# Transformer layer with gated delta-rule heads, top-k attention and gated merge

A Trainium2 kernel in Tile, and a series of changes to it. Each change is traced through the code, then its result is given.

The kernel first builds the normalised and modulated activations in `start`, then streams weight blocks through `load`, `split`, `half` and an epilogue per block, with the head, attention and gate work spawned as generator tasks between matmuls. In `start`, 128 chunks of `w_ada` are loaded into slots of the tag `ada`, split into F32R parts `hi` and `lo`, and multiplied by `c4` into the PSUM bank `acc[w]`. Meanwhile the rows in `xs` are squared, normalised, transposed by `feature`, and turned into `hh` and `hl` by the closures `f1`, `f2` and `f3`, which the list `after` runs in later iterations. Tiles of one tag share `bufs` slots, and a tile's first write waits until every reader of the slot's former tile has finished. Data dependencies between engines are tracked per tile and turned into semaphore waits, while the times kept in `Plan` only choose the order in which tasks are issued.

## The inputs

The reference program's inputs, by name, type and shape:

~~~text
x_prompt: float32 [1, 512, 2048]
x_sample: float32 [1, 64, 2048]
c_prompt: float32 [1, 2048]
c_sample: float32 [1, 2048]
cache_k: float32 [1, 1, 1024, 2, 128]
cache_v: float32 [1, 1, 1024, 2, 128]
cache_idx_k: float32 [1, 1, 1024, 64]
state_gdn: float32 [1, 1, 16, 128, 128]
state_conv: float32 [1, 1, 3, 6144]
norm_w: float32 [1, 2048]
w_ada: float32 [1, 2048, 6144]
b_ada: float32 [1, 6144]
w_in: float32 [1, 2048, 18032]
w_conv: float32 [1, 4, 6144]
a_log: float32 [1, 16]
dt_bias: float32 [1, 16]
gdn_norm_w: float32 [1, 128]
w_branch_a: float32 [1, 2048, 2048]
w_branch_b: float32 [1, 2048, 2048]
w_out: float32 [1, 2048, 2048]
rel_bias: float32 [32, 16]
final_norm_w: float32 [2048]
~~~

## The kernel

This version passes the check below. Parts that the changes do not touch are left out, as marked.

~~~python
import math
from contextlib import ExitStack
import concourse.bass as bass
import concourse.tile as tile
from concourse import mybir
F32 = mybir.dt.float32
F32R = mybir.dt.float32r
I32 = mybir.dt.int32
AF = mybir.ActivationFunctionType
ALU = mybir.AluOpType
AX = mybir.AxisListType
PSUM = bass.MemoryType.PSUM
DRAM = bass.MemoryType.DRAM
D = 2048
KO = 16
TP = 512
TS = 64
T = 576
TX = 579
PAST = 1024
NS = 1088
H = 16
EPS = 1e-6
NEG = -1e30
MARK = -3e38
O_QA, O_ZA, O_BA, O_QB, O_KB, O_VB, O_ZB, O_QI, O_KI, O_GA, O_GB = (
    0, 6144, 8192, 8224, 10272, 10528, 10784, 12832, 13856, 13936, 15984)
def coff(c):
    return 64 * c if c < 8 else 515
class Eng:
    def __init__(self, plan, eng, key):
        self.plan, self.eng, self.key = plan, eng, key
    def __getattr__(self, name):
        f = getattr(self.eng, name)
        def g(*a, **k):
            r = f(*a, **k)
            self.plan.account(self.key, name, a, k)
            return r
        return g
class Task:
    def __init__(self, gen):
        self.gen, self.due, self.done = gen, 0.0, False
class Plan:
    LAT = {"pe": 300, "dve": 350, "act": 350, "pool": 300}
    def __init__(self):
        self.t = {}
        self.ready, self.by = {}, {}
        self.pe = 0.0
        self.tasks = []
        self.stepping = False
        self.held, self.users, self.last, self.banks = {}, {}, {}, {}
    def account(self, key, name, a, k):
# ... lines 53 to 55 left out
        out = k.get("out", a[0] if a else aps[0])
        extra = k.get("accum_out")
        n = 1
        for x in aps:
            m = 1
            for s in x.shape[1:]:
                m *= s
            n = max(n, m)
        lat = self.LAT.get(key, 0)
        start = max(self.t.get(key, 0.0), self.pe,
                    max([0.0] + [self.ready.get(x.name, 0.0) - (lat - 100 if self.by.get(x.name) == key else 0)
                                 for x in aps if x is not out]))
        if name == "dma_start":
            by = 4 * n * out.shape[0]
            self.t[key] = start + 60
            end = start + 2500 + by / 250.0
        else:
# ... lines 73 to 78 left out
            else:
                c = 120 + (2.2 if name == "tensor_tensor" else 1.3) * n
            end = start + c
            self.t[key] = end
            end += lat
        self.ready[out.name], self.by[out.name] = max(end, self.ready.get(out.name, 0.0)), key
        for x in aps:
            self.last[x.name] = end
        if extra is not None:
            self.ready[extra.name], self.by[extra.name] = end, key
    def account_pe(self, out, ins, cost):
        start = max(self.pe, max(self.ready.get(x.name, 0.0) for x in ins))
        self.stalls = getattr(self, "stalls", 0.0) + start - self.pe
        self.pe = start + cost
        for x in ins:
            self.last[x.name] = self.pe
        self.ready[out.name], self.by[out.name] = self.pe + self.LAT["pe"], "pe"
    def spawn(self, gen):
        t = Task(gen)
        t.due = self.pe
        self.tasks.append(t)
        return t
    def step(self, t):
# ... lines 102 to 107 left out
        if c is None:
            t.due = self.pe
        elif isinstance(c, tuple):
            t.due = max(self.pe, self.t.get(c[0], 0.0)) + c[1]
        elif isinstance(c, (int, float)):
            t.due = self.pe + c
        else:
            t.due = max(self.ready.get(x.name, 0.0) for x in c)
    def tick(self):
        if self.stepping:
            return
        self.stepping = True
        for t in list(self.tasks):
            if t.due <= self.pe and not t.done:
                self.step(t)
        self.stepping = False
    def join(self, *ts):
        while any(not t.done for t in ts):
            due = min(t.due for t in self.tasks)
            if due > self.pe:
                self.pe = due
            self.tick()
    def bank(self, pool, key, n, name, count=1):
        while True:
            u = self.banks.setdefault(key, [])
            at = max([0.0] + [self.last.get(x, 0.0) for x in u[-n:][:count]]) if len(u) >= n else 0.0
            if at <= self.pe:
                break
            yield at - self.pe
        t = [pool.tile([128, 512], F32, tag=key, name=f"{name}_{x}") for x in range(count)]
        u += [x.name for x in t]
        return t[0] if count == 1 else t
    def take(self, key, n=1):
        while self.held.get(key, 0) >= n:
            yield 150
        self.held[key] = self.held.get(key, 0) + 1
    def drop(self, key):
        self.held[key] -= 1
    def room(self, key, n):
        u = self.users.setdefault(key, [])
        if len(u) >= n:
            self.join(u[-n])
    def use(self, key, task):
        self.users.setdefault(key, []).append(task)
        return task
    def wait(self, *ts):
        while not all(t.done for t in ts):
            yield 200
class Kern(Plan):
    def __init__(self, tc, ins, outs):
        super().__init__()
        self.tc, self.nc, self.i, self.o = tc, tc.nc, ins, outs
        nc = tc.nc
        self.V = Eng(self, nc.vector, "dve")
        self.A = Eng(self, nc.scalar, "act")
        self.G = Eng(self, nc.gpsimd, "pool")
        self.S = Eng(self, nc.sync, "sp")
    def mm(self, out, lhsT, rhs, start=True, stop=True, **k):
        self.nc.tensor.matmul(out, lhsT, rhs, start=start, stop=stop, **k)
        n = 1
        for s in rhs.shape[1:]:
# ... lines 169 to 172 left out
        if lhsT.dtype == F32R:
            c = max(107, n / 2.4 + 3)
        else:
            c = max(85, 4 * n / 2.4 + 5) if m > 64 else max(60, 2.3 * n / 2.4 + 10)
        self.account_pe(out, [lhsT, rhs], c)
    def T32(self, out, in_):
        k = in_.shape[0]
        self.nc.tensor.transpose(out, in_, self.ident[:k, :k])
        self.account_pe(out, [in_], 109 if k > 64 else 56)
    def rsqrt(self, pool, x, shape, tag):
        V = self.V
        v = pool.tile(shape, I32, tag=tag + "v", name=tag + "v")
        t = pool.tile(shape, F32, tag=tag + "t", name=tag + "t")
        V.tensor_scalar(v, x.bitcast(I32), 1, None, op0=ALU.logical_shift_right)
        V.tensor_scalar(v, v, -1.0, 1597463007.0, op0=ALU.mult, op1=ALU.add)
        y = v.bitcast(F32)
        for _ in range(3):
            V.tensor_tensor(t, y, y, op=ALU.mult)
            V.scalar_tensor_tensor(t, t, -0.5, x, op0=ALU.mult, op1=ALU.mult)
            V.scalar_tensor_tensor(y, t, 1.5, y, op0=ALU.add, op1=ALU.mult)
        return y
    def two(self, g, hi, lo):
        self.A.activation(hi, g, AF.Copy)
        self.V.tensor_tensor(lo, g, hi.bitcast(F32), op=ALU.subtract)
    def add(self, name, srcs, act, epi, pre=None):
        self.stream.append(dict(name=name, srcs=srcs, act=act, epi=epi, pre=pre))
    def win(self, name, c, epi, pre=None, n=128):
        self.add(name, [(self.i["w_in"][0], c, n)], lambda: self.h, epi, pre)
    def load(self, n):
        if n >= len(self.stream):
            return
        d = self.stream[n]
        m = d["m"] = sum(w for _, _, w in d["srcs"])
        raw = d["raw"] = self.wp.tile([128, 2048], F32, tag="wraw", name=f"wraw{n}")
        r3 = raw[:, :KO * m].rearrange("p (k m) -> p k m", m=m)
        at = 0
        for src, c, w in d["srcs"]:
            self.S.dma_start(r3[:, :, at:at + w], src[:, c:c + w].rearrange("(k p) m -> p k m", p=128))
            at += w
    def split(self, n, q, of=4):
# ... lines 213 to 215 left out
        if q == 0:
            d["hi"] = self.wp.tile([128, 2048], F32R, tag="whi", name=f"whi{n}")
            d["lo"] = self.wp.tile([128, 2048], F32R, tag="wlo", name=f"wlo{n}")
# ... lines 219 to 222 left out
    def half(self, n, s, ps, ks, hook=None):
        d = self.stream[n]
        m = d["m"]
        hi = d["hi"][:, :KO * m].rearrange("p (k m) -> p k m", m=m)
        lo = d["lo"][:, :KO * m].rearrange("p (k m) -> p k m", m=m)
        ah, al = d["act"]()
        sl = slice(288 * s, 288 * s + 288)
        i = 0
        for k in ks:
            for w, x in ((hi, ah), (hi, al), (lo, ah)):
                self.mm(ps[:m, :288], w[:, k, :], x[:, k, sl], start=k == 0 and i % 3 == 0, stop=k == KO - 1 and i % 3 == 2)
                i += 1
                if hook:
                    hook(i)
                self.tick()
    def run_tile(self, n):
# ... lines 239 to 241 left out
        def hook0(i):
            if i in (4, 14, 24, 34):
                self.split(n + 1, (i - 4) // 10)
        def hook1(i):
            if i == 10:
                self.load(n + 3)
        for s in range(2):
            ps = self.pm.tile([128, 512], F32, tag="mm", name=f"mm{n}_{s}")
            self.half(n, s, ps, range(KO), hook1 if s else hook0)
            d["epi"](ps, s)
    def consts(self, ctx):
        nc, tc, i = self.nc, self.tc, self.i
        cp = self.cp = ctx.enter_context(tc.tile_pool(name="cp", bufs=1))
        self.ident = cp.tile([128, 128], F32, name="ident")
        self.A.dma_start(self.ident, i["k_ident"])
        self.tri = cp.tile([128, 2, 128], F32, name="tri")
        self.mE = cp.tile([128, 2, 64], F32, name="mE")
        self.ones = cp.tile([128, 1], F32, name="ones")
        self.V.memset(self.ones, 1.0)
        self.pm = ctx.enter_context(tc.tile_pool(name="pm", bufs=3, space=PSUM))
        self.px = ctx.enter_context(tc.tile_pool(name="px", bufs=2, space=PSUM))
        self.pc = ctx.enter_context(tc.tile_pool(name="pc", bufs=2, space=PSUM))
        self.po = ctx.enter_context(tc.tile_pool(name="po", bufs=1, space=PSUM))
        self.dp = ctx.enter_context(tc.tile_pool(name="dp", bufs=1, space=DRAM))
# ... lines 266 to 274 left out
    def tr(self, name):
        return self.bank(self.px, "tr", 2, name)
    def tp(self, name):
        return self.bank(self.pc, "pc", 2, name)
    def now(self, gen):
        try:
            while True:
                c = next(gen)
                self.pe += c
        except StopIteration as e:
            return e.value
    def rows_load(self, pool, parts, name, q):
        n = sum(p.shape[0] for p in parts)
        r = pool.tile([n, 128], F32, name="rows" + name, bufs=1)
        at = 0
        for p in parts:
            q.dma_start(r[at:at + p.shape[0], :], p)
            at += p.shape[0]
        return r
    def rows_T(self, r, out, scale=None):
        n = r.shape[0]
        ps = self.now(self.tr("rowsps"))
        self.T32(ps[:, :n], r)
        if scale is None:
            self.V.tensor_copy(out, ps[:, :n])
        else:
            self.V.tensor_scalar(out, ps[:, :n], scale, None, op0=ALU.mult)
    def small_vectors(self, pool, rows):
        cp, V, A = self.cp, self.V, self.A
        ra, w0, w1, s0, s1 = rows
        v = cp.tile([128, 65], F32, name="veca")
        self.rows_T(ra, v)
        self.nw, self.bada, self.gnw = v[:, 0:16], v[:, 16:64], v[:, 64:65]
        self.cw = cp.tile([128, 4, 48], F32, name="cw")
# ... lines 309 to 311 left out
        self.cst = cp.tile([128, 3, 48], F32, name="cst")
# ... lines 313 to 315 left out
        self.newc = cp.tile([128, 6, 48], F32, name="newc")
    def c_vectors(self, pool, cr):
        V, A = self.V, self.A
        ct = pool.tile([32, 128], F32, name="ctanh", bufs=1)
        A.activation(ct, cr, AF.Tanh, scale=0.5)
        V.scalar_tensor_tensor(ct, ct, 1.0, cr, op0=ALU.add, op1=ALU.mult)
        V.tensor_scalar(ct, ct, 0.5, None, op0=ALU.mult)
        ps = self.now(self.tr("cps"))
        self.T32(ps[:, :32], ct)
        self.cs = self.cp.tile([128, KO, 2], F32, name="cs")
        V.tensor_copy(self.cs, ps[:, :32].rearrange("p (s k) -> p k s", s=2))
        c4 = pool.tile([128, KO, 4], F32R, name="c4", bufs=1)
        self.two(self.cs, c4[:, :, 0:2], c4[:, :, 2:4])
        return c4
    def start(self, ctx, hctx):
        nc, tc, i, A, V, G, S = self.nc, self.tc, self.i, self.A, self.V, self.G, self.S
        hp = hctx.enter_context(tc.tile_pool(name="hp", bufs=1))
        hh = hp.tile([128, KO, T], F32R, name="hh")
        hl = hp.tile([128, KO, T], F32R, name="hl")
        self.h = (hh, hl)
        self.wp = ctx.enter_context(tc.tile_pool(name="wp", bufs=2, side="right"))
        r = lambda a: a.rearrange("o (n p) -> (o n) p", p=128)
        with tc.tile_pool(name="x0", bufs=2, side="right", reuse_waits="tile") as xp:
            cr = self.rows_load(xp, [r(i["c_prompt"]), r(i["c_sample"])], "c", S)
            order = [(g, w, c) for g in range(4) for w in range(2) for c in range(KO)]
            raws = {}
            def load(n):
                if n < len(order):
                    g, w, c = order[n]
                    col = 2048 * w + 512 * g
                    raws[n] = xp.tile([128, 512], F32, tag="ada", name=f"wa{n}", bufs=6)
                    S.dma_start(raws[n], i["w_ada"][0, 128 * c:128 * c + 128, col:col + 512])
            for n in range(6):
                load(n)
            c4 = self.c_vectors(xp, cr)
            xs = []
            for t in range(5):
                n = 128 if t < 4 else 64
                x = xp.tile([128, D], F32, name=f"x{t}", bufs=1)
                src = i["x_prompt"][0, 128 * t:128 * t + 128, :] if t < 4 else i["x_sample"][0]
                xs.append((x, src, n))
            w = i["w_conv"].rearrange("o j (n p) -> (o j n) p", p=128)
            s = i["state_conv"].rearrange("l b j (n p) -> (l b j n) p", p=128)
            rows = [self.rows_load(xp, [r(i["norm_w"]), r(i["b_ada"]), i["gdn_norm_w"]], "a", A),
                    self.rows_load(xp, [w[0:96]], "w0", A), self.rows_load(xp, [w[96:192]], "w1", A),
                    self.rows_load(xp, [s[0:96]], "s0", A), self.rows_load(xp, [s[96:144]], "s1", A)]
            A.dma_start(self.tri, i["k_tri"])
            A.dma_start(self.mE, i["k_mask"])
            A.dma_start(self.diag, i["k_diag"])
            ss = xp.tile([128, 5], F32, name="ss", bufs=1)
            V.memset(ss, 1.0)
            s16 = xp.tile([128, 5, 16], F32, name="s16", bufs=1)
            fill, acc, mod = [], {}, {}
            def square(t, q):
                n = 128 if t < 4 else 64
                scr = xp.tile([128, T], F32, tag="ht", name=f"sq{t}{q}", bufs=3)
                a = xs[t][:n, 512 * q:512 * q + 512]
                if t % 2:
                    G.tensor_tensor(scr[:n, :512], a, a, op=ALU.mult)
                else:
                    A.activation(scr[:n, :512], a, AF.Square)
                V.tensor_reduce(s16[:n, t, 4 * q:4 * q + 4], scr[:n, :512].rearrange("p (a b) -> p a b", b=128), axis=AX.X, op=ALU.add)
            def norm():
                for t in range(5):
                    n = 128 if t < 4 else 64
                    V.tensor_reduce(ss[:n, t:t + 1], s16[:n, t, :], axis=AX.X, op=ALU.add)
                V.tensor_scalar(ss, ss, 1.0 / D, EPS, op0=ALU.mult, op1=ALU.add)
                rs = self.rsqrt(xp, ss, [128, 5], "rx")
                for t in range(5):
                    n = 128 if t < 4 else 64
                    V.tensor_scalar(xs[t][:n], xs[t][:n], rs[:n, t:t + 1], None, op0=ALU.mult)
            def fin(g, w):
                row = xp.tile([4, T], F32, tag="ht", name=f"row{g}{w}", bufs=3)
                V.tensor_copy(row[:, :512], acc[w][:4, :])
                def f():
                    ps = self.now(self.tr(f"adaT{g}{w}"))
                    for j in range(4):
                        self.T32(ps[:, 4 * j:4 * j + 4], row[:, 128 * j:128 * j + 128])
                    m = mod[g, w] = xp.tile([128, 4, 2], F32, tag=f"mod{w}", name=f"mod{g}{w}")
                    v = ps[:, 0:16].rearrange("p (a b) -> p a b", b=4)
                    b = self.bada[:, 16 * w + 4 * g:16 * w + 4 * g + 4]
                    V.tensor_tensor(m, v[:, :, 0:2], b.unsqueeze(2).to_broadcast([128, 4, 2]), op=ALU.add)
                    V.tensor_tensor(m, m, v[:, :, 2:4], op=ALU.add)
                    if w:
                        V.scalar_tensor_tensor(m, m, 1.0, self.nw[:, 4 * g:4 * g + 4].unsqueeze(2).to_broadcast([128, 4, 2]),
                                               op0=ALU.add, op1=ALU.mult)
                return f
            def feature(g, j):
                def f():
                    k = 4 * g + j
                    sh, a = mod[g, 0], mod[g, 1]
                    ps, ps2 = self.now(self.bank(self.px, "tr", 2, f"xT{k}", 2))
                    for t in range(4):
                        self.T32(ps[:, 128 * t:128 * t + 128], xs[t][:, 128 * k:128 * k + 128])
                    self.T32(ps2[:, :64], xs[4][:64, 128 * k:128 * k + 128])
                    def f1():
                        h = xp.tile([128, T], F32, tag="ht", name=f"h{k}", bufs=3)
                        V.tensor_scalar(h[:, :TP], ps, a[:, j, 0:1], sh[:, j, 0:1], op0=ALU.mult, op1=ALU.add)
                        V.tensor_scalar(h[:, TP:], ps2[:, :64], a[:, j, 1:2], sh[:, j, 1:2], op0=ALU.mult, op1=ALU.add)
                        def f2():
                            A.activation(hh[:, k, :], h, AF.Copy)
                            def f3():
                                V.tensor_tensor(hl[:, k, :], h, hh[:, k, :].bitcast(F32), op=ALU.subtract)
                                fill.extend(product(x, k) for x in range(4))
                            after.append((1, f3))
                        after.append((1, f2))
                    after.append((0, f1))
                return f
            def product(x, k):
                return lambda: self.half(x // 2, x % 2, pss[x], [k])
            pss = [self.pm.tile([128, 512], F32, tag="mm", name=f"mmp{x}") for x in range(3)]
            pss.append(self.po.tile([128, 512], F32, tag="po", name="mmp3"))
            todo = [(t, q) for t in range(5) for q in range(4)]
            late, todo_f, after, budget = [], [], [], 0
            def run_after():
                now = list(after)
                after.clear()
                for d, f in now:
                    if d:
                        after.append((d - 1, f))
                    else:
                        f()
            for n, (g, w, c) in enumerate(order):
                hi = xp.tile([128, 512], F32R, tag="adah", name=f"wah{n}", bufs=4)
                lo = xp.tile([128, 512], F32R, tag="adal", name=f"wal{n}", bufs=4)
                raw = raws.pop(n)
                if n % 8 == 7:
                    V.tensor_copy(hi, raw)
                else:
                    A.activation(hi, raw, AF.Copy)
                (G if n % 4 == 1 else V).tensor_tensor(lo, raw, hi.bitcast(F32), op=ALU.subtract)
                run_after()
                load(n + 6)
                if n % 4 == 0 and n < 20:
                    x, src, m = xs[n // 4]
                    S.dma_start(x[:m], src)
                    xs[n // 4] = x
                if todo and n >= 7 + 4 * todo[0][0]:
                    square(*todo.pop(0))
                if n == 10:
                    self.small_vectors(xp, rows)
                if n == 29:
                    norm()
                if n in (20, 26):
                    self.load((n - 20) // 6)
                if 32 <= n < 48 and n % 2 == 0:
                    self.split((n - 32) // 8, (n - 32) // 2 % 4)
                if n == 52:
                    self.load(2)
                if c == 0:
                    acc[w] = self.now(self.tp(f"ada{g}{w}"))
                for j, ww in enumerate((hi, lo)):
                    self.mm(acc[w][:4, :], c4[:, c, :], ww, start=c == 0 and j == 0, stop=c == KO - 1 and j == 1)
                budget = min(budget + 330, 760)
                while n >= 48 and budget > 0 and fill:
                    budget -= 380
                    fill.pop(0)()
                for f in late:
                    f()
                late = []
                if todo_f and n % 3 == 0:
                    todo_f.pop(0)()
                if c == KO - 1:
                    late.append(fin(g, w))
                    if w:
                        for j in range(4):
                            todo_f.append(feature(g, j))
            for f in late:
                f()
            n = 0
            while todo_f or after:
                run_after()
                if todo_f and n % 2 == 0:
                    todo_f.pop(0)()
                n += 1
            for f in fill:
                f()
        return pss
    def misc_epi(self, ps, s):
        sl = slice(288 * s, 288 * s + 288)
        if s == 0:
            self.mT = self.p1.tile([128, T], F32, name="mT", bufs=1)
        self.A.activation(self.mT[:112, sl], ps[:112, :288], AF.Copy)
        self.V.tensor_copy(self.kiT[64:128, sl], ps[:64, :288])
        if s == 1:
            self.misc_task = self.spawn(self.misc())
    def misc(self):
# ... lines 503 to 506 left out
        mt = p.tile([128, 5, 112], F32, name="mt", bufs=1)
        G.memset(mt[64:128, 4, :], 0.0)
        pt = yield from self.tr("mtp")
        for t in range(4):
            self.T32(pt[:, 112 * t:112 * t + 112], mT[:112, 128 * t:128 * t + 128])
        V.tensor_copy(mt[:, 0:4, :].rearrange("p a b -> p (a b)"), pt[:, :448])
        pt = yield from self.tr("mtp2")
        self.T32(pt[:64, :112], mT[:112, TP:T])
        V.tensor_copy(mt[:64, 4, :], pt[:64, :112])
        dtb = p.tile([128, 2, 16], F32, name="dtb", bufs=1)
# ... lines 517 to 530 left out
        ea = p.tile([128, 16], F32, name="ea", bufs=1)
        A.activation(ea, dtb[:, 1, :], AF.Exp)
        x = p.tile(sh, F32, name="sx", bufs=1)
        V.tensor_tensor(x, mt[:, :, 96:112], dtb[:, 0, :].unsqueeze(1).to_broadcast(sh), op=ALU.add)
        e = p.tile(sh, F32, name="se", bufs=1)
        nx = p.tile(sh, F32, name="snx", bufs=1)
# ... lines 537 to 541 left out
        u = p.tile(sh, F32, name="su", bufs=1)
        V.tensor_scalar(u, e, 1.0, None, op0=ALU.add)
        ln = p.tile(sh, F32, name="sln", bufs=1)
        yield [u]
        A.activation(ln, u, AF.Ln)
        z = p.tile(sh, F32, name="sz", bufs=1)
# ... lines 548 to 554 left out
        V.tensor_tensor(e, e, u, op=ALU.mult)
        V.scalar_tensor_tensor(x, x, 0.0, e, op0=ALU.max, op1=ALU.add)
        g = p.tile(sh, F32, name="g", bufs=1)
        V.scalar_tensor_tensor(g, x, -1.0, ea.unsqueeze(1).to_broadcast(sh), op0=ALU.mult, op1=ALU.mult)
        yield [g]
        gc = self.gc
        gl = p.tile(sh, F32, name="gl", bufs=1)
# ... lines 562 to 567 left out
        gr = p.tile([16, TX], F32, name="gr", bufs=1)
# ... lines 569 to 582 left out
    def cache_idx(self):
        i, p = self.i, self.p1
        c = p.tile([128, 8, 2, 64], F32, name="cik", bufs=1)
        src = i["cache_idx_k"].rearrange("l b (t p) c -> p (l b t) c", p=128)
        for s in range(2):
            self.S.dma_start(c[:, :, s, :], src)
        yield [c]
        for g in range(2):
            pt = yield from self.tr(f"cikp{g}")
            for t in range(4):
                self.T32(pt[:, 128 * t:128 * t + 128], c[:, 4 * g + t, :, :].rearrange("p a b -> p (a b)"))
            self.V.tensor_copy(self.kiT[:, T + 512 * g:T + 512 * g + 512], pt)
            yield None
    def kv_epi(self, which, n):
        def epi(ps, s):
            if s == 0:
                self.room("kvT", 2)
                self.kvT[which, n] = self.p1.tile([128, T], F32, tag="kvT", name=f"kvT{which}{n}")
            kT = self.kvT[which, n]
            self.A.activation(kT[:, 288 * s:288 * s + 288], ps[:, :288], AF.Copy)
            if s == 1:
                self.use("kvT", self.spawn(self.kv(which, n, kT)))
        return epi
    def kv(self, which, n, kT):
        o, p, V = self.o, self.p1, self.V
        yield from self.wait(*self.users["kvT"][:-1])
        if n == 0:
            self.tok[which] = p.tile([128, 5, 256], F32, tag="kvtok", name="tok" + which, bufs=1)
# ... lines 611 to 628 left out
    def qi_epi(self, m):
        def epi(ps, s):
            A, V, p = self.A, self.V, self.p1
            if s == 0:
                self.room("qi", 2)
                self.qi = p.tile([128, TP], F32, tag="qi", name=f"qi{m}")
                A.activation(self.qi[:, :288], ps[:, :288], AF.Copy)
            else:
                A.activation(self.qi[:, 288:], ps[:, :224], AF.Copy)
                qs = self.qss[m % 2]
                for b in range(2):
                    R = slice(64 * b, 64 * b + 64)
# ... lines 641 to 643 left out
    def score(self, m, qi, qs):
# ... lines 645 to 651 left out
        for s in range(2):
            R = slice(64 * s, 64 * s + 64)
# ... lines 654 to 661 left out
        for n, (q, k, w, acc, sc, first) in enumerate(units):
# ... lines 663 to 666 left out
            r = p.tile([128, 512], F32, tag="relu", name=f"relu{m}_{n}")
# ... lines 668 to 675 left out
    def topk_all(self):
        A, V = self.A, self.V
        accs, acs = self.msk, self.msks
        up = self.p1.tile([64, NS], F32, name="accup", bufs=1)
# ... lines 680 to 687 left out
    def topk(self, a, k, name):
        V = self.V
        for r in range(k // 8):
            m = self.ap.tile([128, 8], F32, tag="max8", name=f"max8{name}{r}", bufs=2)
# ... lines 692 to 696 left out
    def topk_out(self, a):
        V, acs = self.V, self.msks
        if a.shape[1] == NS:
            for s in (1, 0):
                V.tensor_scalar(acs[64 * s:64 * s + 64, :], acs[:64, :], -2e38, NEG, op0=ALU.is_gt, op1=ALU.mult)
        else:
            V.tensor_scalar(a, a, -2e38, NEG, op0=ALU.is_gt, op1=ALU.mult)
    def topks(self):
        for t in (1, 2, 3):
            yield from self.topk(self.msk[t], 128, f"p{t}")
        yield from self.topk(self.msks[:64, :], 256, "s")
    def conv_epi(self, j, h):
        m = 16 * j + h
        def epi(ps, s):
            A, V, G, p = self.A, self.V, self.G, self.p2
            if s == 0:
                self.room("raw", 2)
                raw = self.craw = p.tile([128, 582], F32, tag="raw", name=f"raw{m}")
# ... lines 715 to 723 left out
    def conv(self, j, h, raw):
# ... lines 725 to 731 left out
        y = p.tile([128, TX], F32, tag="cv", name=f"cv{m}", bufs=1)
# ... lines 733 to 739 left out
        th = p.tile([128, TX], F32, tag="th", name=f"th{m}", bufs=1)
        A.activation(th, y, AF.Tanh)
        yield [th]
        if j == 2:
            yield from self.take("vT")
            dst = st["vT"] = p.tile([128, TX], F32, tag="vT", name=f"vT{h}", bufs=1)
        else:
            dst = st["qk"[j]] = p.tile([128, TX], F32, tag="qk"[j], name="qk"[j] + str(h), bufs=2 + j)
# ... lines 748 to 755 left out
    def tokens(self, st, nm, src, s):
        h, V = st["h"], self.V
        dst = st[nm] = self.p2.tile([128, 5, 128], F32, tag=nm, name=f"{nm}{h}")
# ... lines 759 to 767 left out
    def vtok(self, st):
        yield from self.tokens(st, "kd", st["k"], self.kds[:, :, st["h"]])
        yield [st["vT"]]
        yield from self.tokens(st, "vb", st["vT"], st["brk"])
        self.drop("vT")
    def decays(self, st):
# ... lines 774 to 776 left out
        gB = st["gB"] = p.tile([128, TX], F32, tag="gB", name=f"gB{h}")
# ... lines 778 to 780 left out
        d = p.tile(sh, F32, tag="dd", name=f"dd{h}", bufs=1)
# ... lines 782 to 784 left out
        for s in range(2):
            R = slice(64 * s, 64 * s + 64)
# ... lines 787 to 789 left out
        e1 = p.tile(sh, F32, tag="e1", name=f"e1{h}", bufs=3)
        e2 = p.tile(sh, F32, tag="e2", name=f"e2{h}")
# ... lines 792 to 799 left out
    def within(self, name, k, x):
        pk = yield from self.tr(name)
        for c in range(9):
            a, R = coff(c), slice(64 * (c % 2), 64 * (c % 2) + 64)
            self.mm(pk[R, 64 * (c // 2):64 * (c // 2) + 64], k[:, a:a + 64], x[:, a:a + 64])
        return pk[:, 0:320].rearrange("p (a b) -> p a b", b=64)
    def front_k(self, st):
# ... lines 807 to 811 left out
        dg = p.tile(sh, F32, tag="dd", name=f"dg{h}", bufs=1)
        ss = p.tile([128, 5], F32, tag="ssk", name=f"ssk{h}")
# ... lines 814 to 823 left out
        sc = p.tile([128, 3, 5], F32, tag="sc", name=f"sc{h}", bufs=3)
# ... lines 825 to 831 left out
    def front_q(self, st):
# ... lines 833 to 835 left out
        sq = p.tile([128, TX], F32, tag="th", name=f"sq{h}", bufs=1)
# ... lines 837 to 846 left out
        ss = p.tile([128, 5], F32, tag="ssq", name=f"ssq{h}")
# ... lines 848 to 852 left out
        gl = st["gl"] = p.tile([128, 9], F32, tag="egl", name=f"egl{h}")
# ... lines 854 to 857 left out
    def solve(self, st):
# ... lines 859 to 861 left out
        TT = p.tile([128, 5, 64], F32, tag="TT", name=f"TT{h}")
        T1 = p.tile([128, 5, 32], F32, tag="T1", name=f"T1{h}")
# ... lines 864 to 867 left out
        dN = self.dp.tile([128, 5, 64], F32, tag="dN", name=f"dN{h}", bufs=2)
        S.dma_start(dN, N)
        yield [dN]
        MX = p.tile([128, 32, 32], F32, tag="M", name=f"M{h}", bufs=1)
        M, X = MX[0:20], MX[64:84]
# ... lines 873 to 878 left out
        tmp = p.tile([20, 256], F32, tag="Mt", name=f"Mt{h}", bufs=1)
# ... lines 880 to 888 left out
        dX = self.dp.tile([2, 20, 32, 32], F32, tag="dX", name=f"dX{h}", bufs=2)
# ... lines 890 to 901 left out
        Z = p.tile([128, 5, 32], F32, tag="Z", name=f"Z{h}", bufs=1)
# ... lines 903 to 919 left out
    def scan(self, st):
# ... lines 921 to 926 left out
        S0 = p.tile([128, 128], F32, tag="S0", name=f"S0{h}", bufs=1)
        S_.dma_start(S0, i["state_gdn"][0, 0, h])
        yield [TT, kd, vb]
        ot = p.tile([128, 5, 128], F32, tag="ot", name=f"ot{h}", bufs=1)
        S = None
        for c in (0, 1, 8, 2, 3, 4, 5, 6, 7):
            a, t, R = coff(c), c // 2, slice(64 * (c % 2), 64 * (c % 2) + 64)
            Sc = S0 if c == 8 else S
            po = self.po.tile([128, 512], F32, tag="po", name=f"po{h}{c}")
            if Sc is not None:
# ... lines 937 to 939 left out
                r = p.tile([128, 128], F32, tag="r", name=f"r{h}{c}")
# ... lines 941 to 947 left out
            x = p.tile([128, 128], F32, tag="x", name=f"x{h}{c}")
# ... lines 949 to 953 left out
            Sn = p.tile([128, 128], F32, tag="S", name=f"S{h}{c}", bufs=3)
# ... lines 955 to 962 left out
            else:
                S = Sn
        S_.dma_start(o["new_gdn_prompt"][0, 0, h], S)
        self.drop("po")
        os = p.tile([128, 5], F32, tag="os", name=f"os{h}")
        G.memset(os[64:128, 4:5], 1.0)
        for t in range(5):
            n = 128 if t < 4 else 64
            scr = p.tile([128, 128], F32, tag="scr", name=f"scr{h}{t}", bufs=1)
            A.activation(scr[:n], ot[:n, t, :], AF.Square, accum_out=os[:n, t:t + 1])
        yield [os]
        fs = p.tile([128, 2, 5], F32, tag="fs", name=f"fs{h}")
# ... lines 975 to 984 left out
        oT = p.tile([128, T], F32, tag="oT", name=f"oT{h}", bufs=1)
# ... lines 986 to 1006 left out
    def q_pre(self, h):
        def pre():
            if h >= 2:
                self.join(self.heads[h - 2]["scan"])
        return pre
    def bias_setup(self):
        i, p, V, S = self.i, self.p3, self.V, self.S
        oh = p.tile([32, 512], F32, tag="L", name="oh", bufs=3)
        S.dma_start(oh, i["k_onehot"])
        rb = p.tile([32, 16], F32, name="rb", bufs=1)
        S.dma_start(rb, i["rel_bias"])
        self.far = p.tile([128, 16], F32, name="far", bufs=1)
# ... lines 1019 to 1022 left out
        f = p.tile([16, 512], F32, tag="PT", name="bf", bufs=2)
        V.tensor_copy(f, ps[:16, :])
        self.fars = p.tile([128, 8], F32, name="fars", bufs=1)
# ... lines 1026 to 1031 left out
    def toeplitz(self, h, n, w):
        a = self.d_F[h]
        return bass.AP(tensor=a.tensor, offset=a.offset + 127, ap=[[383, n], [1, w]])
    def conv_out(self):
        o, p = self.o, self.p3
        f = self.newc.rearrange("p a b -> p (a b)")
        for g, name in enumerate(("prompt", "sample")):
            dst = o["new_conv_" + name].rearrange("l b j (m p) -> (l b j m) p", p=128)
            for a, n in ((0, 96), (96, 48)):
                pt = yield from self.tr(f"nc{g}{a}")
                self.T32(pt[:n, :128], f[:, 144 * g + a:144 * g + a + n])
                r = p.tile([128, 128], F32, tag="ncr", name=f"ncr{g}{a}")
# ... lines 1044 to 1046 left out
    def kv_load(self, n):
        i, p, S = self.i, self.p3, self.S
        KT = p.tile([128, T], F32, tag="KT", name=f"KT{n}", bufs=1)
        S.dma_start(KT, self.d_kT[n])
        V = p.tile([128, 13, 128], F32, tag="V", name=f"V{n}", bufs=1)
# ... lines 1052 to 1054 left out
        KC = p.tile([128, PAST], F32, tag="KC", name=f"KC{n}", bufs=1)
        self.kvs = (KT, KC, V)
        for g in range(2):
            k = p.tile([128, 4, 128], F32, tag="kst", name=f"kst{n}{g}", bufs=1)
# ... lines 1059 to 1066 left out
    def attend(self, a):
# ... lines 1068 to 1071 left out
        KT, KC, VV = self.kvs
        BT = p.tile([128, 256], F32, tag="BT", name=f"BT{h}")
# ... lines 1074 to 1078 left out
        po = self.po.tile([128, 512], F32, tag="po", name=f"ob{h}")
        Ls = {}
        def logits(t):
# ... lines 1082 to 1086 left out
            L = Ls[t] = p.tile([128, 512], F32, tag="L", name=f"L{h}{t}", bufs=3)
# ... lines 1088 to 1091 left out
        def values(t):
            nk = 128 * t + 128
            L = Ls[t]
# ... lines 1095 to 1097 left out
            PT = p.tile([128, 512], F32, tag="PT", name=f"PT{h}{t}", bufs=2)
# ... lines 1099 to 1111 left out
    def softmax(self, L, mask, name, tag):
        V, A, p = self.V, self.A, self.p3
        s = p.tile([128, 4], F32, tag="sm" + tag, name="sm" + name, bufs=4)
# ... lines 1115 to 1122 left out
    def attend_sample(self, m):
        V, A, S, p = self.V, self.A, self.S, self.p3
        KT, KC, VV = self.kvs
# ... lines 1126 to 1128 left out
        BT = p.tile([128, 192], F32, tag="BTs", name=f"BTs{m}")
# ... lines 1130 to 1133 left out
        L = p.tile([128, NS], F32, tag="Ls", name=f"Ls{m}", bufs=1)
# ... lines 1135 to 1146 left out
        po = self.po.tile([128, 512], F32, tag="po", name=f"obs{m}")
        for g in range(3):
# ... lines 1149 to 1156 left out
            PT = p.tile([128, 512], F32, tag="PTs", name=f"PTs{m}{g}", bufs=2)
# ... lines 1158 to 1183 left out
    def qb_epi(self, h):
        def epi(ps, s):
            A, V, p = self.A, self.V, self.p3
            if s == 0:
                a = self.att[h] = dict(h=h)
                a["qT"] = p.tile([128, TP], F32, tag="qT", name=f"qT{h}")
                if h % 2 == 0:
                    a["qs"] = p.tile([128, 128], F32, tag="qs", name=f"qs{h}")
# ... lines 1192 to 1197 left out
    def silu2(self, p, ps, s, dst, name):
        th = p.tile([128, 288], F32, tag="zth", name=f"zth{name}{s}")
        self.A.activation(th, ps[:, :288], AF.Tanh, scale=0.5)
        self.V.scalar_tensor_tensor(dst[:, 288 * s:288 * s + 288], th, 1.0, ps[:, :288], op0=ALU.add, op1=ALU.mult)
    def zb_epi(self, h):
        def epi(ps, s):
            p, a = self.p3, self.att[h]
            if s == 0:
                a["zt"] = p.tile([128, T], F32, tag="zt", name=f"zt{h}", bufs=4)
            self.silu2(p, ps, s, a["zt"], f"b{h}")
            if s == 1:
# ... lines 1209 to 1212 left out
                a["gb"] = p.tile([128, T], F32, tag="gb", name=f"gb{h}", bufs=3)
                a["task"] = self.spawn(self.attend(a))
        return epi
    def gate_epi(self, b, j):
        def epi(ps, s):
            if s == 0:
                self.room(self.gpool(), 2)
                self.gth = self.gpool().tile([128, T], F32, tag="gth", name=f"gth{b}{j}")
# ... lines 1221 to 1224 left out
        return epi
    def store(self, dst, src):
        yield [src]
        self.S.dma_start(dst, src)
    def gate_vectors(self):
# ... lines 1230 to 1232 left out
        def load(n):
            if n < 16:
                g, kc = chunks[n]
                col = 4096 + 512 * g
                raws[n] = p.tile([128, 2048], F32, tag="gada", name=f"gada{n}", bufs=2)
                self.S.dma_start(raws[n].rearrange("p (k m) -> p k m", m=512),
                                 i["w_ada"][0, kc * 512:(kc + 1) * 512, col:col + 512].rearrange("(k p) m -> p k m", p=128))
        load(0)
        load(1)
        for n, (g, kc) in enumerate(chunks):
            if kc == 0:
                acc = [p.tile([128, 512], F32, tag=f"gacc{s}", name=f"gacc{s}{g}") for s in range(2)]
# ... lines 1245 to 1255 left out
            if kc == 3:
# ... lines 1257 to 1260 left out
                r = p.tile([128, 4, 2], F32, tag="gr", name=f"gr{g}")
# ... lines 1262 to 1264 left out
    def za_epi(self, h):
        def epi(ps, s):
            p = self.p5
            if s == 0:
                self.room("za", 1)
                self.oa = p.tile([128, T], F32, tag="oa", name=f"oa{h}")
                self.S.dma_start(self.oa, self.d_oa[h])
                self.zt = p.tile([128, T], F32, tag="zt5", name=f"zta{h}", bufs=1)
# ... lines 1273 to 1276 left out
    def gated(self, h, oa, zt):
        yield [oa, zt]
        self.V.tensor_tensor(oa, oa, zt, op=ALU.mult)
        yield [oa]
        self.two(oa, self.ga[0][:, h, :], self.ga[1][:, h, :])
    def ya_pre(self, j):
        def pre():
            self.room("br", 2)
            self.ta = self.p6.tile([128, T], F32, tag="oa", name=f"ta{j}")
            self.S.dma_start(self.ta, self.d_t[0, j])
        return pre
    def ya_epi(self, j):
        def epi(ps, s):
            sl = slice(288 * s, 288 * s + 288)
            t = self.ta
            self.V.scalar_tensor_tensor(t[:, sl], t[:, sl], 1.0, ps[:, :288], op0=ALU.add, op1=ALU.mult)
            if s == 1:
                self.use("br", self.spawn(self.store(self.d_ya[j], t)))
        return epi
    def load_gb(self):
        for h in range(H):
            t = self.p6.tile([128, T], F32, tag="gbl", name=f"gbl{h}")
            self.S.dma_start(t, self.d_gb[h])
            yield [t]
            self.two(t, self.gb[0][:, h, :], self.gb[1][:, h, :])
            yield 4000
    def yb_pre(self, j):
        def pre():
# ... lines 1305 to 1308 left out
            self.tb = self.p6.tile([128, T], F32, tag="oa", name=f"tb{j}")
            self.S.dma_start(self.tb, self.d_t[1, j])
            self.yl = self.p6.tile([128, T], F32, tag="gbl", name=f"yl{j}")
# ... lines 1312 to 1314 left out
        def epi(ps, s):
            sl = slice(288 * s, 288 * s + 288)
            t = self.tb
            self.V.scalar_tensor_tensor(t[:, sl], t[:, sl], 1.0, ps[:, :288], op0=ALU.add, op1=ALU.mult)
            self.V.tensor_tensor(t[:, sl], t[:, sl], self.yl[:, sl], op=ALU.add)
            if s == 1:
                self.use("br", self.spawn(self.merge(j, t)))
        return epi
    def merge(self, j, t):
        yield [t]
        self.two(t, self.mg[0][:, j, :], self.mg[1][:, j, :])
    def wo_pre(self, j):
        def pre():
            if j == 0:
                self.open_final()
        return pre
    def wo_epi(self, j):
        def epi(ps, s):
            A, p = self.A, self.p8
            if s == 0:
                self.room("og", 2)
                self.og = p.tile([128, T], F32, tag="og", name=f"og{j}")
# ... lines 1337 to 1342 left out
    def out_cols(self, j, g):
# ... lines 1344 to 1354 left out
        for t in range(5):
            n = 128 if t < 4 else 64
            scr = p.tile([128, 128], F32, tag="fscr", name=f"fscr{j}{t}")
            A.activation(scr[:n], x[:n, t, c], AF.Square, accum_out=self.sq[:n, t, j:j + 1])
    def finish(self):
        V, A, G, p, o, x = self.V, self.A, self.G, self.p8, self.o, self.x
        ss = p.tile([128, 5], F32, name="ssf", bufs=1)
# ... lines 1362 to 1384 left out
        def gate(n, pre=None):
            for _ in range(n):
                b, j = gates.pop(0)
                self.win(f"g{b}{j}", cols[b] + 128 * j, self.gate_epi(b, j), pre)
                pre = None
# ... lines 1390 to 1410 left out
    def pool(self, name, side="right", bufs=2):
        c = ExitStack()
        return c, c.enter_context(self.tc.tile_pool(name=name, bufs=bufs, side=side, reuse_waits="tile"))
    def drain(self):
        while self.tasks:
            self.join(*self.tasks)
    def open_gdn(self):
        self.drain()
        self.c1.close()
        self.c2, self.p2 = self.pool("p2")
        self.gpool = lambda: self.p2
        self.topk_task = self.spawn(self.topks())
    def open_att(self):
        self.drain()
        self.c2.close()
        self.c3, self.p3 = self.pool("p3")
        self.gpool = lambda: self.p3
        self.bias_task = self.spawn(self.bias_setup())
        self.spawn(self.conv_out())
        self.qb_pre(0)()
    def open_gates(self):
        self.drain()
        self.c3.close()
        self.catt.close()
        self.c4, self.p4 = self.pool("p4")
        self.gpool = lambda: self.p4
        self.spawn(self.gate_vectors())
    def open_ga(self):
        self.drain()
        self.c4.close()
        self.cga, p = self.pool("gp", bufs=1)
        self.ga = [p.tile([128, KO, T], F32R, name=f"ga{s}") for s in range(2)]
        self.c5, self.p5 = self.pool("p5", side="left")
    def open_branch(self):
# ... lines 1445 to 1449 left out
        self.gb = [p.tile([128, KO, T], F32R, name=f"gb{s}") for s in range(2)]
        self.gb_task = self.spawn(self.load_gb())
        self.ya_pre(0)()
    def close_ga(self):
        self.cga.close()
        self.cmg, p = self.pool("mp", bufs=1)
        self.mg = [p.tile([128, KO, T], F32R, name=f"mg{s}") for s in range(2)]
    def open_final(self):
# ... lines 1458 to 1462 left out
        self.x = p.tile([128, 5, D], F32, name="xf", bufs=1)
        S.dma_start(self.x[:, 0:4, :], i["x_prompt"][0].rearrange("(t p) d -> p t d", p=128))
        S.dma_start(self.x[:64, 4, :], i["x_sample"][0])
        self.fw = p.tile([128, D], F32, name="fw", bufs=1)
        S.dma_start(self.fw, i["final_norm_w"].partition_broadcast(128))
        self.sq = p.tile([128, 5, KO], F32, name="sqf", bufs=1)
        self.V.memset(self.sq[64:128, 4, :], 1.0)
    def run(self):
        tc = self.tc
        with ExitStack() as ctx:
# ... lines 1473 to 1475 left out
            self.wi = cp.tile([128, 4, 16], F32, name="wi")
            self.wis = cp.tile([128, 8], F32, name="wis")
            for n in ("beta", "gc", "egc", "kds"):
                setattr(self, n, cp.tile([128, 5, 16], F32, name=n))
            self.gate = cp.tile([128, KO, 2], F32, name="gate")
            self.diag = cp.tile([128, 64], F32, name="diag")
# ... lines 1482 to 1488 left out
            self.msk = [self.ap.tile([128, 128 * t + 128], F32, name=f"msk{t}") for t in range(4)]
            self.msks = self.ap.tile([128, NS], F32, name="msks")
            self.c1, self.p1 = self.pool("p1")
            p = self.p1
            self.kiT = p.tile([128, T + PAST], F32, name="kiT", bufs=1)
            self.qss = []
            for b in range(2):
                q = p.tile([128, 128], F32, name=f"qss{b}", bufs=1)
# ... lines 1497 to 1535 left out
_INS = ["x_prompt", "x_sample", "c_prompt", "c_sample", "cache_k", "cache_v", "cache_idx_k", "state_gdn",
        "state_conv", "norm_w", "w_ada", "b_ada", "w_in", "w_conv", "a_log", "dt_bias", "gdn_norm_w",
        "w_branch_a", "w_branch_b", "w_out", "rel_bias", "final_norm_w"]
_OUTS = [("y_prompt", (1, 512, 2048)), ("y_sample", (1, 64, 2048)),
# ... lines 1540 to 1545 left out
def kernel(**inputs):
# ... lines 1547 to 1553 left out
    for n, a in data.items():
        arrays["in_" + n] = a
        ins[n] = nc.dram_tensor("in_" + n, a.shape, mybir.dt.from_np(a.dtype), kind="ExternalInput").ap()
    for n, shape in _OUTS:
        outs[n] = nc.dram_tensor("out_" + n, shape, F32, kind="ExternalOutput").ap()
# ... lines 1559 to 1563 left out
~~~

## The check

Each version is built for the chip and then run in the instruction-level simulator with its race detector on. The run must end, and the outputs must be finite and agree with the reference within bounds. A version can fail by a data race (a PSUM bank conflict among them), a semaphore race, a deadlock, NaN or inf, wrong values, a read of memory that it has not written, or a refusal by the build. The simulator fills memory that was never written with NaN and refuses most reads of bytes that still belong to an earlier tile. Tile gives a tile its slot at its first write; tiles of one tag take their slots in the order in which the code first writes them, while other ready work may be reordered; a deadlock over slots is found when the kernel is built.

## Change 1, to the kernel above

~~~diff
--- before.py
+++ after.py
@@ -362,28 +362,30 @@
             A.dma_start(self.tri, i["k_tri"])
             A.dma_start(self.mE, i["k_mask"])
             A.dma_start(self.diag, i["k_diag"])
-            ss = xp.tile([128, 5], F32, name="ss", bufs=1)
+            ss = xp.tile([128, 6], F32, name="ss", bufs=1)
             V.memset(ss, 1.0)
-            s16 = xp.tile([128, 5, 16], F32, name="s16", bufs=1)
+            s16 = xp.tile([128, 5, 8], F32, name="s16", bufs=1)
             fill, acc, mod = [], {}, {}
             def square(t, q):
-                n = 128 if t < 4 else 64
                 scr = xp.tile([128, T], F32, tag="ht", name=f"sq{t}{q}", bufs=3)
-                a = xs[t][:n, 512 * q:512 * q + 512]
                 if t % 2:
-                    G.tensor_tensor(scr[:n, :512], a, a, op=ALU.mult)
+                    a = xs[t][:, 512 * q:512 * q + 512]
+                    G.tensor_tensor(scr[:, :512], a, a, op=ALU.mult)
+                    V.tensor_reduce(s16[:, t, 2 * q:2 * q + 2], scr[:, :512].rearrange("p (a b) -> p a b", b=256), axis=AX.X, op=ALU.add)
                 else:
-                    A.activation(scr[:n, :512], a, AF.Square)
-                V.tensor_reduce(s16[:n, t, 4 * q:4 * q + 4], scr[:n, :512].rearrange("p (a b) -> p a b", b=128), axis=AX.X, op=ALU.add)
+                    for e in range(2):
+                        A.activation(scr[:, 256 * e:256 * e + 256], xs[t][:, 512 * q + 256 * e:512 * q + 256 * e + 256], AF.Square,
+                                     accum_out=s16[:, t, 2 * q + e:2 * q + e + 1])
             def norm():
-                for t in range(5):
-                    n = 128 if t < 4 else 64
-                    V.tensor_reduce(ss[:n, t:t + 1], s16[:n, t, :], axis=AX.X, op=ALU.add)
+                V.tensor_reduce(ss[:, 0:4], s16[:, 0:4, :], axis=AX.X, op=ALU.add)
+                V.tensor_reduce(ss[:, 4:5], s16[:, 4, 0:4], axis=AX.X, op=ALU.add)
+                V.tensor_copy(ss[:64, 5:6], ss[64:128, 4:5])
+                V.tensor_tensor(ss[:64, 4:5], ss[:64, 4:5], ss[:64, 5:6], op=ALU.add)
+                V.tensor_copy(ss[64:128, 4:5], ss[:64, 4:5])
                 V.tensor_scalar(ss, ss, 1.0 / D, EPS, op0=ALU.mult, op1=ALU.add)
-                rs = self.rsqrt(xp, ss, [128, 5], "rx")
-                for t in range(5):
-                    n = 128 if t < 4 else 64
-                    V.tensor_scalar(xs[t][:n], xs[t][:n], rs[:n, t:t + 1], None, op0=ALU.mult)
+                return self.rsqrt(xp, ss, [128, 6], "rx")
+            def scaled(t):
+                V.tensor_scalar(xs[t], xs[t], rs[:, t:t + 1], None, op0=ALU.mult)
             def fin(g, w):
                 row = xp.tile([4, T], F32, tag="ht", name=f"row{g}{w}", bufs=3)
                 V.tensor_copy(row[:, :512], acc[w][:4, :])
~~~

The change halves the partial sums in `s16`, squares all 128 partitions of every `xs[t]`, folds two halves of `ss` column 4 together, and moves the scaling from `norm` into a new function `scaled`. Two things are to be checked: whether rows 64 to 127 of `xs[4]` are written before `square` reads them, and whether every `xs[t]` is multiplied by its `rs` column before `feature` transposes it.

The tile `x4` has 128 partitions and a slot of its own. Its only write is `S.dma_start(x[:m], src)` at n = 16, where `m` is 64 from `n = 128 if t < 4 else 64`. `todo` still holds (4, 0) to (4, 3). One entry is popped per iteration from n = 7, so (4, 0) comes up at n = 23. With `t % 2` equal to 0, ScalarE then squares `xs[t][:, ...]` without a row limit. Rows 64 to 127 have no writer, so the wait for the DMA covers half of what is read, and the first activation on `xs[4]` reads unwritten memory. `V.tensor_copy(ss[:64, 5:6], ss[64:128, 4:5])` carries those rows' sums into the sample's norm.

At the second place, `if n == 29:` calls `norm()` and drops the value it returns, and nothing in `start` calls `scaled` or assigns `rs`. `feature` therefore transposes unscaled rows from n = 33 on. That fault gives wrong values, which are compared only after the run, while the read at n = 23 is met during it.

Verdict: it reads memory that it has not written, or goes out of bounds.

Result: the version read memory that it had not written, or went out of bounds.

~~~text
RuntimeError: Attempt to read data for sbuf tensor x4_137 (id: 34) accessed memory that's partially uninitialized
~~~

## Change 2, to the kernel above

~~~diff
--- before.py
+++ after.py
@@ -368,7 +368,7 @@
             fill, acc, mod = [], {}, {}
             def square(t, q):
                 n = 128 if t < 4 else 64
-                scr = xp.tile([128, T], F32, tag="ht", name=f"sq{t}{q}", bufs=3)
+                scr = xp.tile([128, T], F32, tag="ht", name=f"sq{t}{q}")
                 a = xs[t][:n, 512 * q:512 * q + 512]
                 if t % 2:
                     G.tensor_tensor(scr[:n, :512], a, a, op=ALU.mult)
@@ -385,7 +385,7 @@
                     n = 128 if t < 4 else 64
                     V.tensor_scalar(xs[t][:n], xs[t][:n], rs[:n, t:t + 1], None, op0=ALU.mult)
             def fin(g, w):
-                row = xp.tile([4, T], F32, tag="ht", name=f"row{g}{w}", bufs=3)
+                row = xp.tile([4, T], F32, tag="ht", name=f"row{g}{w}")
                 V.tensor_copy(row[:, :512], acc[w][:4, :])
                 def f():
                     ps = self.now(self.tr(f"adaT{g}{w}"))
@@ -409,7 +409,7 @@
                         self.T32(ps[:, 128 * t:128 * t + 128], xs[t][:, 128 * k:128 * k + 128])
                     self.T32(ps2[:, :64], xs[4][:64, 128 * k:128 * k + 128])
                     def f1():
-                        h = xp.tile([128, T], F32, tag="ht", name=f"h{k}", bufs=3)
+                        h = xp.tile([128, T], F32, tag="ht", name=f"h{k}")
                         V.tensor_scalar(h[:, :TP], ps, a[:, j, 0:1], sh[:, j, 0:1], op0=ALU.mult, op1=ALU.add)
                         V.tensor_scalar(h[:, TP:], ps2[:, :64], a[:, j, 1:2], sh[:, j, 1:2], op0=ALU.mult, op1=ALU.add)
                         def f2():
@@ -482,12 +482,10 @@
                             todo_f.append(feature(g, j))
             for f in late:
                 f()
-            n = 0
             while todo_f or after:
                 run_after()
-                if todo_f and n % 2 == 0:
+                if todo_f:
                     todo_f.pop(0)()
-                n += 1
             for f in fill:
                 f()
         return pss
~~~

The change drops `bufs=3` from the tag `ht`, leaving the pool's two slots, and lets the closing loop pop a `feature` on every pass. Two things are to be checked: whether the `ht` slot that each later `h{k}` waits for can be freed by `f3` without that later write, and whether `f1` has read `ps` and `ps2` before the next `feature` overwrites their banks.

`todo_f` receives features 12 to 15 at n = 127, so the closing loop pops them in passes 0 to 3. `feature` appends `(0, f1)`, `f1` appends `(1, f2)`, `f2` appends `(1, f3)`, and `run_after` spends a pass on each 1. So `f1` of 12, 13 and 14 comes in passes 1, 2 and 3, and `f3` of 12 in pass 5, `f3` of 13 in pass 6.

At the first write of `h14`, `h12` and `h13` hold both `ht` slots. The last reader of `h12` is `V.tensor_tensor(hl[:, k, :], h, hh[:, k, :].bitcast(F32), op=ALU.subtract)`, issued on V two passes behind that write, which is also on V. The Trainium skill's TensorE page calls VectorE's queue strict FIFO. So `h14` waits for `f3` of 12, and, as `tc.manual_schedule()` keeps V's instructions in the order written, `f3` of 12 stands behind `h14`: three tiles on two slots, and the circle is closed.

At the second place, each pass runs `f1` ahead of the next pop, which is the right order. But `f1` of 14 never reads `ps` and `ps2`, so both `tr` banks stay taken and feature 15's first transpose stops as well.

Verdict: it deadlocks.

Result: the version deadlocked.

~~~text
DeadlockException: Deadlock detected!
Tile wraw4_1814 (needed by I-1815, InstDMACopy from kernel.py::36) is waiting for a slot of tag 'wraw' of pool 'wp' (bufs=2); all of that tag's slots are held by wraw2_813, wraw3_1804.
Tile xT15_0_1718 (needed by I-1720, InstMatmult from kernel.py::180) is waiting for a slot of tag 'tr' of pool 'px' (bufs=2); all of that tag's slots are held by xT14_0_1707, xT14_1_1708.
Tile h14_1715 (needed by I-1716, InstTensorScalarPtr from kernel.py::36) is waiting for a slot of tag 'ht' of pool 'x0' (bufs=2); all of that tag's slots are held by h12_1694, h13_1704.
If the tiles on a line above must be live at the same time, raise bufs= for their tag or give some of them another tag.
  line 1557, in kernel: with tile.TileContext(nc) as tc:
~~~

## Change 3, to the kernel above

~~~diff
--- before.py
+++ after.py
@@ -439,7 +439,7 @@
                 hi = xp.tile([128, 512], F32R, tag="adah", name=f"wah{n}", bufs=4)
                 lo = xp.tile([128, 512], F32R, tag="adal", name=f"wal{n}", bufs=4)
                 raw = raws.pop(n)
-                if n % 8 == 7:
+                if n % 4 == 3:
                     V.tensor_copy(hi, raw)
                 else:
                     A.activation(hi, raw, AF.Copy)
~~~

The change makes `V.tensor_copy` instead of `A.activation` write `hi` for every fourth weight chunk, where it was every eighth. Two things are to be checked: whether `hi` written as F32R by `V.tensor_copy` and the `lo` subtracted from it still add up to `raw`, and whether each `adah` and `adal` slot is rewritten only after the matmuls into `acc[w]` have read it.

`V.tensor_copy(hi, raw)` now serves 32 of the 128 chunks instead of 16. It already wrote this F32R tile from the same F32 source at n = 7, 15 and so on. The next line subtracts `hi.bitcast(F32)` from `raw`, so it reads the very bits that V stored, and `lo` takes the remainder. The added chunks have `n % 4` equal to 3, so the subtraction is on V as well. The Trainium skill's VectorE page says that such a same-engine read after write needs a semaphore, and the tracked dependency on `hi` supplies it. The two matmuls over `(hi, lo)` add both parts.

`adah` and `adal` have four slots each, so chunk n + 4 takes chunk n's. The readers of chunk n are the subtraction and two matmuls, all issued in iteration n, and the new first write waits for them whichever engine makes it. Those matmuls need only `c4`, `hi`, `lo` and their `pc` bank, whose former group was copied to `row` at its own last chunk. Every wait points to earlier code, so no slot wait can close on itself.

Verdict: it passes the check.

Result: the version passed the check.

## Change 4, to the kernel above

~~~diff
--- before.py
+++ after.py
@@ -343,9 +343,9 @@
                 if n < len(order):
                     g, w, c = order[n]
                     col = 2048 * w + 512 * g
-                    raws[n] = xp.tile([128, 512], F32, tag="ada", name=f"wa{n}", bufs=6)
+                    raws[n] = xp.tile([128, 512], F32, tag="ada", name=f"wa{n}", bufs=8)
                     S.dma_start(raws[n], i["w_ada"][0, 128 * c:128 * c + 128, col:col + 512])
-            for n in range(6):
+            for n in range(8):
                 load(n)
             c4 = self.c_vectors(xp, cr)
             xs = []
@@ -368,7 +368,7 @@
             fill, acc, mod = [], {}, {}
             def square(t, q):
                 n = 128 if t < 4 else 64
-                scr = xp.tile([128, T], F32, tag="ht", name=f"sq{t}{q}", bufs=3)
+                scr = xp.tile([128, T], F32, tag="ht", name=f"sq{t}{q}")
                 a = xs[t][:n, 512 * q:512 * q + 512]
                 if t % 2:
                     G.tensor_tensor(scr[:n, :512], a, a, op=ALU.mult)
@@ -385,7 +385,7 @@
                     n = 128 if t < 4 else 64
                     V.tensor_scalar(xs[t][:n], xs[t][:n], rs[:n, t:t + 1], None, op0=ALU.mult)
             def fin(g, w):
-                row = xp.tile([4, T], F32, tag="ht", name=f"row{g}{w}", bufs=3)
+                row = xp.tile([4, T], F32, tag="ht", name=f"row{g}{w}")
                 V.tensor_copy(row[:, :512], acc[w][:4, :])
                 def f():
                     ps = self.now(self.tr(f"adaT{g}{w}"))
@@ -409,7 +409,7 @@
                         self.T32(ps[:, 128 * t:128 * t + 128], xs[t][:, 128 * k:128 * k + 128])
                     self.T32(ps2[:, :64], xs[4][:64, 128 * k:128 * k + 128])
                     def f1():
-                        h = xp.tile([128, T], F32, tag="ht", name=f"h{k}", bufs=3)
+                        h = xp.tile([128, T], F32, tag="ht", name=f"h{k}")
                         V.tensor_scalar(h[:, :TP], ps, a[:, j, 0:1], sh[:, j, 0:1], op0=ALU.mult, op1=ALU.add)
                         V.tensor_scalar(h[:, TP:], ps2[:, :64], a[:, j, 1:2], sh[:, j, 1:2], op0=ALU.mult, op1=ALU.add)
                         def f2():
@@ -417,9 +417,9 @@
                             def f3():
                                 V.tensor_tensor(hl[:, k, :], h, hh[:, k, :].bitcast(F32), op=ALU.subtract)
                                 fill.extend(product(x, k) for x in range(4))
-                            after.append((1, f3))
-                        after.append((1, f2))
-                    after.append((0, f1))
+                            after.append(f3)
+                        after.append(f2)
+                    after.append(f1)
                 return f
             def product(x, k):
                 return lambda: self.half(x // 2, x % 2, pss[x], [k])
@@ -430,14 +430,11 @@
             def run_after():
                 now = list(after)
                 after.clear()
-                for d, f in now:
-                    if d:
-                        after.append((d - 1, f))
-                    else:
-                        f()
+                for f in now:
+                    f()
             for n, (g, w, c) in enumerate(order):
-                hi = xp.tile([128, 512], F32R, tag="adah", name=f"wah{n}", bufs=4)
-                lo = xp.tile([128, 512], F32R, tag="adal", name=f"wal{n}", bufs=4)
+                hi = xp.tile([128, 512], F32R, tag="adah", name=f"wah{n}", bufs=3)
+                lo = xp.tile([128, 512], F32R, tag="adal", name=f"wal{n}", bufs=3)
                 raw = raws.pop(n)
                 if n % 8 == 7:
                     V.tensor_copy(hi, raw)
@@ -445,7 +442,7 @@
                     A.activation(hi, raw, AF.Copy)
                 (G if n % 4 == 1 else V).tensor_tensor(lo, raw, hi.bitcast(F32), op=ALU.subtract)
                 run_after()
-                load(n + 6)
+                load(n + 8)
                 if n % 4 == 0 and n < 20:
                     x, src, m = xs[n // 4]
                     S.dma_start(x[:m], src)
@@ -482,12 +479,10 @@
                             todo_f.append(feature(g, j))
             for f in late:
                 f()
-            n = 0
             while todo_f or after:
                 run_after()
-                if todo_f and n % 2 == 0:
+                if todo_f:
                     todo_f.pop(0)()
-                n += 1
             for f in fill:
                 f()
         return pss
~~~

The change deepens `ada` to eight slots, cuts `ht` to two and `adah` and `adal` to three, removes the delays from `after`, and pops a `feature` on every closing pass. Two things are to be checked: whether at most two `ht` tiles among `scr`, `row` and `h` are live at each first write, and whether `load(n + 8)` refills an `ada` slot only after `hi` and `lo` have read it.

`run_after` now calls each entry at once, so a feature popped in iteration n has `f1`, `f2` and `f3` at n + 1, n + 2 and n + 3. Main-loop pops are three apart, so `f3` of one feature precedes `f1` of the next. Each `scr` is reduced in its own `square` call, and each `row` is transposed one iteration after its write, the last one right after the main loop. In the closing loop, pass 3 runs `f3` of 12, `f2` of 13 and `f1` of 14 in that order, so the last reader of `h12` is issued ahead of the first write of `h14`. Two `ht` slots suffice.

The only readers of `raw` are the copy into `hi` and the subtraction into `lo`. Both are issued in iteration n before `load(n + 8)`, whose DMA takes chunk n's slot out of eight and waits for both. With three slots, `hi` and `lo` of chunk n + 3 wait for matmuls issued in iteration n. Per partition, `ada` grows by 4096 bytes, `adah` and `adal` shrink by 2048 each and `ht` by 2304, so the pool needs less space.

Verdict: it passes the check.

Result: the version passed the check.

## Change 5, to the kernel above

~~~diff
--- before.py
+++ after.py
@@ -368,7 +368,7 @@
             fill, acc, mod = [], {}, {}
             def square(t, q):
                 n = 128 if t < 4 else 64
-                scr = xp.tile([128, T], F32, tag="ht", name=f"sq{t}{q}", bufs=3)
+                scr = xp.tile([128, T], F32, tag="ht", name=f"sq{t}{q}")
                 a = xs[t][:n, 512 * q:512 * q + 512]
                 if t % 2:
                     G.tensor_tensor(scr[:n, :512], a, a, op=ALU.mult)
@@ -385,7 +385,7 @@
                     n = 128 if t < 4 else 64
                     V.tensor_scalar(xs[t][:n], xs[t][:n], rs[:n, t:t + 1], None, op0=ALU.mult)
             def fin(g, w):
-                row = xp.tile([4, T], F32, tag="ht", name=f"row{g}{w}", bufs=3)
+                row = xp.tile([4, T], F32, tag="ht", name=f"row{g}{w}")
                 V.tensor_copy(row[:, :512], acc[w][:4, :])
                 def f():
                     ps = self.now(self.tr(f"adaT{g}{w}"))
@@ -409,7 +409,7 @@
                         self.T32(ps[:, 128 * t:128 * t + 128], xs[t][:, 128 * k:128 * k + 128])
                     self.T32(ps2[:, :64], xs[4][:64, 128 * k:128 * k + 128])
                     def f1():
-                        h = xp.tile([128, T], F32, tag="ht", name=f"h{k}", bufs=3)
+                        h = xp.tile([128, T], F32, tag="ht", name=f"h{k}")
                         V.tensor_scalar(h[:, :TP], ps, a[:, j, 0:1], sh[:, j, 0:1], op0=ALU.mult, op1=ALU.add)
                         V.tensor_scalar(h[:, TP:], ps2[:, :64], a[:, j, 1:2], sh[:, j, 1:2], op0=ALU.mult, op1=ALU.add)
                         def f2():
~~~

The change drops `bufs=3` from the three tiles of tag `ht`, so `scr`, `row` and `h` share the pool's two slots, with the delays in `after` kept. Two things are to be checked: whether `f3` of `h{k}` is issued before `f1` writes the tile two features later, and whether a `row` from `fin` finds a slot whose readers do not depend on that `row`.

With the delays kept, a feature popped in iteration n has `f1` at n + 1, `f2` at n + 3 and `f3` at n + 5. Main-loop pops are three apart, so `f1` two features later falls at n + 7, after that `f3`. The closing loop pops 12, 13 and 14 in passes 0, 2 and 4. `f1` of 12 runs in pass 1, and `f2` of 12 with `f1` of 13 in pass 3. In pass 5 the list is `f3` of 12, `f2` of 13, `f1` of 14, in that order. The last reader of `h12` therefore stands ahead of the first write of `h14` on V, and two slots are enough.

The `row` meeting a live `h` is the one at n = 79. Feature 7, popped at n = 75, has its `f3` at n = 80, so `h7` keeps one slot. `h6` had its `f3` at n = 77, so `row` takes that slot from readers already issued. At n = 15 the former users of both slots are `scr` tiles, each reduced in its own `square` call. The `T32` reads of such a `row` come one iteration later and need `row`, `ident` and a `tr` bank, so no circle forms.

Verdict: it passes the check.

Result: the version passed the check.
